# A change to a kernel

A Trainium2 kernel in Tile for eight cores. Each change is traced through the code before it is run; then its result is given, and at the end why.

## The reference

~~~python
import jax, jax.numpy as jnp
from jax import lax
import numpy as np
D_MODEL = 1024
BATCH = 1
SEQ = 512
DEPTH = 1
D_RNN = 1280
N_RNN_BLOCKS = 10
RNN_BLOCK = D_RNN // N_RNN_BLOCKS
RNN_CONV_WIDTH = 4
LRU_C = 8.0
N_HEADS = 8
HEAD_DIM = 128
D_ATTN = N_HEADS * HEAD_DIM
Q_BLOCK = 128
D_FF = 3 * D_MODEL
FFN_CONV_WIDTH = 3
RMS_EPS = 1e-6
SPLIT_SIZES = (D_RNN, D_RNN, D_ATTN, D_ATTN, D_ATTN, N_HEADS, 2 * D_MODEL)
D_IN = sum(SPLIT_SIZES)
N_MOD = 6
kernel_name = "hybrid_rglru_fox_convffn_adaln"
def rmsnorm(x, g):
    xf = x.astype(jnp.float32)
    y = xf * lax.rsqrt(jnp.mean(xf * xf, axis=-1, keepdims=True) + RMS_EPS)
    return (y * g.astype(jnp.float32)).astype(x.dtype)
def modulate(h, shift, scale):
    return h * (1 + scale[:, None, :]) + shift[:, None, :]
def causal_dwconv(x, w, b):
    K = w.shape[0]
    S = x.shape[1]
    xp = jnp.pad(x, ((0, 0), (K - 1, 0), (0, 0)))
    y = b
    for k in range(K):
        y = y + xp[:, k:k + S, :] * w[k]
    return y
def block_diag_linear(x, w, b):
    B, S, _ = x.shape
    xb = x.reshape(B, S, N_RNN_BLOCKS, RNN_BLOCK)
    return jnp.einsum('bsnc,ncd->bsnd', xb, w).reshape(B, S, D_RNN) + b
def rg_lru(x, w_a, b_a, w_i, b_i, lam):
    r = jax.nn.sigmoid(block_diag_linear(x, w_a, b_a)).astype(jnp.float32)
    i = jax.nn.sigmoid(block_diag_linear(x, w_i, b_i))
    log_a = -LRU_C * r * jax.nn.softplus(-lam.astype(jnp.float32))
    a = jnp.exp(log_a)
    mult = jnp.sqrt(-jnp.expm1(2.0 * log_a))
    u = mult * (i * x).astype(jnp.float32)
    def combine(left, right):
        a_l, b_l = left
        a_r, b_r = right
        return a_l * a_r, a_r * b_l + b_r
    _, h = lax.associative_scan(combine, (a, u), axis=1)
    return h.astype(x.dtype)
def forgetting_attention(q, k, v, log_f):
    B, S, H, Dh = q.shape
    F = jnp.cumsum(log_f, axis=1).transpose(0, 2, 1)
    qh = (q * (Dh ** -0.5)).transpose(0, 2, 1, 3)
    kh = k.transpose(0, 2, 1, 3)
    vh = v.transpose(0, 2, 1, 3)
    outs = []
    for blk in range(S // Q_BLOCK):
        q0 = blk * Q_BLOCK
        q1 = q0 + Q_BLOCK
        s = jnp.einsum('bhqd,bhkd->bhqk', qh[:, :, q0:q1], kh[:, :, :q1],
                       preferred_element_type=jnp.float32)
        s = s + F[:, :, q0:q1, None] - F[:, :, None, :q1]
        mask = (q0 + jnp.arange(Q_BLOCK))[:, None] >= jnp.arange(q1)[None, :]
        s = jnp.where(mask, s, -jnp.inf)
        p = jax.nn.softmax(s, axis=-1)
        outs.append(jnp.einsum('bhqk,bhkd->bhqd', p.astype(vh.dtype), vh[:, :, :q1]))
    o = jnp.concatenate(outs, axis=2)
    return o.transpose(0, 2, 1, 3).reshape(B, S, H * Dh)
def setup_float32(seed: int = 0) -> dict:
    key = jax.random.key(0)
    ks = iter(jax.random.split(key, 40))
    nrm = lambda shape, s: jax.random.normal(next(ks), shape, jnp.float32) * s
    L = DEPTH
    a0 = jax.random.uniform(next(ks), (L, D_RNN), jnp.float32, 0.9, 0.999)
    return {
        "x": nrm((BATCH, SEQ, D_MODEL), 1.0),
        "c": nrm((BATCH, D_MODEL), 1.0),
        "w_ada": nrm((L, D_MODEL, N_MOD * D_MODEL), D_MODEL ** -0.5),
        "b_ada": nrm((L, N_MOD * D_MODEL), 0.01),
        "g_norm1": 1.0 + nrm((L, D_MODEL), 0.02),
        "w_in": nrm((L, D_MODEL, D_IN), D_MODEL ** -0.5),
        "w_rnn_conv": nrm((L, RNN_CONV_WIDTH, D_RNN), RNN_CONV_WIDTH ** -0.5),
        "b_rnn_conv": nrm((L, D_RNN), 0.01),
        "w_lru_a": nrm((L, N_RNN_BLOCKS, RNN_BLOCK, RNN_BLOCK), RNN_BLOCK ** -0.5),
        "b_lru_a": nrm((L, D_RNN), 0.01),
        "w_lru_i": nrm((L, N_RNN_BLOCKS, RNN_BLOCK, RNN_BLOCK), RNN_BLOCK ** -0.5),
        "b_lru_i": nrm((L, D_RNN), 0.01),
        "lru_lambda": jnp.log(a0) - jnp.log1p(-a0),
        "b_fgate": 3.0 + nrm((L, N_HEADS), 0.1),
        "w_proj_rnn": nrm((L, D_RNN, D_MODEL), D_RNN ** -0.5),
        "w_proj_attn": nrm((L, D_ATTN, D_MODEL), D_ATTN ** -0.5),
        "w_out": nrm((L, D_MODEL, D_MODEL), D_MODEL ** -0.5),
        "g_norm2": 1.0 + nrm((L, D_MODEL), 0.02),
        "w_ffn_up": nrm((L, D_MODEL, 2 * D_FF), D_MODEL ** -0.5),
        "w_ffn_conv": nrm((L, FFN_CONV_WIDTH, D_FF), FFN_CONV_WIDTH ** -0.5),
        "b_ffn_conv": nrm((L, D_FF), 0.01),
        "w_ffn_down": nrm((L, D_FF, D_MODEL), D_FF ** -0.5),
        "w_ada_final": nrm((D_MODEL, 2 * D_MODEL), D_MODEL ** -0.5),
        "b_ada_final": nrm((2 * D_MODEL,), 0.01),
        "g_final": 1.0 + nrm((D_MODEL,), 0.02),
    }
def reference_float32(x, c, w_ada, b_ada, g_norm1, w_in, w_rnn_conv, b_rnn_conv, w_lru_a, b_lru_a,
              w_lru_i, b_lru_i, lru_lambda, b_fgate, w_proj_rnn, w_proj_attn, w_out, g_norm2,
              w_ffn_up, w_ffn_conv, b_ffn_conv, w_ffn_down, w_ada_final, b_ada_final, g_final):
    B, S, _ = x.shape
    c_act = jax.nn.silu(c)
    split_idx = [int(v) for v in np.cumsum(SPLIT_SIZES)[:-1]]
    for l in range(DEPTH):
        mod = c_act @ w_ada[l] + b_ada[l]
        shift1, scale1, gate1, shift2, scale2, gate2 = jnp.split(mod, N_MOD, axis=-1)
        h = modulate(rmsnorm(x, g_norm1[l]), shift1, scale1)
        z = h @ w_in[l]
        xr, gr, q, k, v, fl, mg = jnp.split(z, split_idx, axis=-1)
        xr = causal_dwconv(xr, w_rnn_conv[l], b_rnn_conv[l])
        hr = rg_lru(xr, w_lru_a[l], b_lru_a[l], w_lru_i[l], b_lru_i[l], lru_lambda[l])
        y_rnn = jax.nn.gelu(gr, approximate=True) * hr
        log_f = jax.nn.log_sigmoid(fl.astype(jnp.float32) + b_fgate[l].astype(jnp.float32))
        y_attn = forgetting_attention(q.reshape(B, S, N_HEADS, HEAD_DIM),
                                      k.reshape(B, S, N_HEADS, HEAD_DIM),
                                      v.reshape(B, S, N_HEADS, HEAD_DIM), log_f)
        g_r, g_a = jnp.split(jax.nn.sigmoid(mg), 2, axis=-1)
        merged = g_r * (y_rnn @ w_proj_rnn[l]) + g_a * (y_attn @ w_proj_attn[l])
        x = x + gate1[:, None, :] * (merged @ w_out[l])
        h = modulate(rmsnorm(x, g_norm2[l]), shift2, scale2)
        gf, uf = jnp.split(h @ w_ffn_up[l], 2, axis=-1)
        gf = causal_dwconv(gf, w_ffn_conv[l], b_ffn_conv[l])
        y_ffn = (jax.nn.gelu(gf, approximate=True) * uf) @ w_ffn_down[l]
        x = x + gate2[:, None, :] * y_ffn
    shift_f, scale_f = jnp.split(c_act @ w_ada_final + b_ada_final, 2, axis=-1)
    return modulate(rmsnorm(x, g_final), shift_f, scale_f)
_drawn_inputs = setup_float32
def setup_float32(seed=0):
    import zlib
    import numpy as np
    out = dict(_drawn_inputs(seed))
    spreads = {}
    factors = {'b_ada': 3.691,
     'g_norm1': 5.088,
     'b_rnn_conv': 8.0,
     'b_lru_a': 35.389,
     'b_lru_i': 31.582,
     'b_fgate': 64.0,
     'g_norm2': 4.952,
     'b_ffn_conv': 37.322,
     'b_ada_final': 5.46,
     'g_final': 9.714}
    for name, (base, spread) in spreads.items():
        noise = np.random.default_rng([zlib.crc32(name.encode()), seed]).standard_normal(out[name].shape)
        drawn = base * np.exp(spread * noise) if base else spread * noise
        out[name] = __import__('jax').numpy.asarray(drawn.astype(out[name].dtype))
    for name, factor in factors.items():
        out[name] = (out[name] * factor).astype(out[name].dtype)
    return out
def setup_inputs():
    return {k: jnp.asarray(v).astype(jnp.bfloat16) for k, v in setup_float32(0).items()}
def reference(**inputs):
    out = reference_float32(**{k: v.astype(jnp.float32) for k, v in inputs.items()})
    return jax.tree.map(lambda v: v.astype(jnp.bfloat16), out)
~~~

## The kernel

This version passes the check below. Parts that the changes do not touch are left out, as marked.

~~~python
import concourse.bass as bass
from concourse import mybir
BF = mybir.dt.bfloat16
F32 = mybir.dt.float32
ALU = mybir.AluOpType
ACT = mybir.ActivationFunctionType
EPS = 1e-6
def input_shard_spec():
    return {}
def kernel(tc, ins, outs):
    nc = tc.nc
    V, S, P, T, Y = nc.vector, nc.scalar, nc.gpsimd, nc.tensor, nc.sync
    G = [list(range(8))]
    ds = bass.ds
    out = outs[0]
    EN = mybir.EngineType
    with (
        tc.sbuf_pool(name="w", bufs=1) as wp,
        tc.sbuf_pool(name="a", bufs=1) as ap_,
        tc.psum_pool(name="ps", bufs=6) as psp,
        tc.psum_pool(name="pq", bufs=2) as psq,
    ):
        def wt(shape, name, dt=BF):
            return wp.tile(shape, dt, name=name)
        def at0(shape, name, dt=BF):
            return ap_.tile(shape, dt, name=name)
        def et(shape, name, dt=BF):
            return ep.tile(shape, dt, name=name)
        def pst(shape=(128, 512), dt=F32):
            return psp.tile(list(shape), dt, name="ps", tag="ps")
# ... lines 31 to 37 stand in the diff
        mt_g = at0([128, 8, 64], "mt_g")
        mod2 = at0([128, 8, 4], "mod2", F32)
        h2x = [at0([128, 8, 4, 64], f"h2x{i}") for i in range(2)]
        mod3 = at0([128, 8, 2], "mod3", F32)
        dn_g = [at0([128, 8, 256], f"dn_g{h}") for h in range(2)]
        o_g = [at0([128, 8, 256], f"o_g{h}") for h in range(2)]
        ms = tc.manual_schedule(engines={EN.PE, EN.Activation, EN.SP, EN.DVE})
        ms.__enter__()
        ident = wt([128, 192], "ident")
        P.memset(ident[:], 0.0)
        P.affine_select(out=ident[:], in_=ident[:], compare_op=ALU.not_equal, fill=1.0, base=0,
                        pattern=[[-1, 192]], channel_multiplier=1)
        cst = wt([128, 4], "cst", F32)
        P.memset(cst[:, 0:1], EPS)
        P.memset(cst[:, 1:2], 0.25000003)
        P.memset(cst[:, 2:4], 1.0)
        ones = wt([128, 128], "ones")
        P.memset(ones[:], 1.0)
        tri = wt([128, 512], "tri")
        P.memset(tri[:], 1.0)
        P.affine_select(out=tri[:], in_=tri[:], compare_op=ALU.is_ge, fill=0.0, base=0,
                        pattern=[[1, 512]], channel_multiplier=-1)
        cmn = wt([128, 128], "cmn")
        P.memset(cmn[:], 0.0)
        P.affine_select(out=cmn[:], in_=cmn[:], compare_op=ALU.is_ge, fill=-1e30, base=0,
                        pattern=[[-1, 128]], channel_multiplier=1)
        dmy = wt([128, 8], "dmy", F32)
        dmi = [0]
        def table(func):
            S.activation(dmy[:, dmi[0]:dmi[0] + 1], cst[:, 2:3], func)
            dmi[0] += 1
        pid = Y.partition_id()
        vid = V.partition_id()
        s4 = pid // 4
        mb = pid + 1 + s4
        lloc = (pid % 4) * 16
        lbase = s4 * 640 + lloc
        vs4 = vid // 4
        vmb = vid + 1 + vs4
        vloc = (vid % 4) * 16
        prm1 = wt([16, 128], "prm1")
        S.dma_start(out=prm1[0:8, :], in_=ins["c"].rearrange("o (r p) -> (o r) p", p=128))
        S.dma_start(out=prm1[8:16, :], in_=ins["g_norm1"].rearrange("o (r p) -> (o r) p", p=128))
        table(ACT.Tanh)
        prm2 = wt([80, 128], "prm2")
        P.dma_start(out=prm2[0:40, :], in_=ins["w_rnn_conv"].rearrange("o k (b p) -> (o k b) p", p=128))
        for i, nm in enumerate(("b_rnn_conv", "b_lru_a", "b_lru_i", "lru_lambda")):
            P.dma_start(out=prm2[40 + 10 * i:50 + 10 * i, :], in_=ins[nm].rearrange("o (b p) -> (o b) p", p=128))
        xs = wt([64, 1024], "xs")
        Y.dma_start(out=xs[:], in_=ins["x"][0, ds(pid * 64, 64), :])
        wada = ins["w_ada"].rearrange("o (k p) n -> p (o k) n", p=128)
        wa1 = wt([128, 8, 256], "wa1")
        Y.dma_start(out=wa1[:], in_=wada[:, :, ds(pid * 256, 256)])
        prmb = wt([2, 128], "prmb")
        Y.dma_start(out=prmb[:], in_=ins["b_ada"][:, ds(pid * 256, 256)].rearrange("o (r p) -> (o r) p", p=128))
        win = ins["w_in"].rearrange("o (k p) n -> p (o k) n", p=128)
        def lw(name, off, n):
            t = wt([128, 8, n], name)
# ... lines 96 to 108 stand in the diff
        for i, nm in ((0, "w_lru_a"), (1, "w_lru_i")):
            wsrc = ins[nm].rearrange("o b c d -> c (o b) d")
            Y.dma_start(out=wlm[:, i, :], in_=wsrc[:, ds(mb, 1), :].rearrange("c b d -> c (b d)"))
            Y.dma_start(out=wll[:, i, 0:128], in_=wsrc[:, ds(s4 * 5, 1), :].rearrange("c b d -> c (b d)"))
        wk = lw("wk", pid * 128 + 3584, 128)
        wv = lw("wv", pid * 128 + 4608, 128)
        wgm = lw("wgm", mb * 128 + 1280, 128)
        wmg = wt([128, 2, 8, 128], "wmg")
        for j in range(2):
            Y.dma_start(out=wmg[:, j, :, :], in_=win[:, :, ds(pid * 128 + 5640 + 1024 * j, 128)])
        wpr = wt([128, 8, 128], "wpr")
        wprs = ins["w_proj_rnn"].rearrange("o (k p) n -> p (o k) n", p=128)
        for i in range(2):
            Y.dma_start(out=wpr[:, 4 * i:4 * i + 4, :], in_=wprs[:, 5 * i + 1:5 * i + 5, ds(pid * 128, 128)])
        wpl = wt([128, 2, 128], "wpl")
        for a in range(2):
            Y.dma_start(out=wpl[64 * a:64 * a + 64, :, :],
                        in_=ins["w_proj_rnn"][0, a * 640:a * 640 + 128, ds(pid * 128, 128)].rearrange("(j p) n -> p j n", j=2))
        wpa = wt([128, 8, 128], "wpa")
        Y.dma_start(out=wpa[:], in_=ins["w_proj_attn"].rearrange("o (k p) n -> p (o k) n", p=128)[:, :, ds(pid * 128, 128)])
        prm3 = wt([40, 128], "prm3")
        P.memset(prm3[:], 0.0)
        Y.dma_start(out=prm3[0:4, :], in_=ins["b_ada"][:, ds(pid * 512 + 2048, 512)].rearrange("o (r p) -> (o r) p", p=128))
        Y.dma_start(out=prm3[4:6, :], in_=ins["b_ada_final"][ds(pid * 256, 256)].rearrange("(r p) -> r p", p=128))
        wa2 = wt([128, 8, 512], "wa2")
        for i in range(2):
            Y.dma_start(out=wa2[:, 4 * i:4 * i + 4, :], in_=wada[:, 4 * i:4 * i + 4, ds(pid * 512 + 2048, 512)])
        Y.dma_start(out=prm3[8:16, :], in_=ins["g_norm2"].rearrange("o (r p) -> (o r) p", p=128))
        Y.dma_start(out=prm3[16:24, :], in_=ins["g_final"].rearrange("(r p) -> r p", p=128))
        wo = wt([128, 8, 1024], "wo")
        for i in range(4):
            Y.dma_start(out=wo[:, 2 * i:2 * i + 2, :], in_=ins["w_out"].rearrange("o (k p) n -> p (o k) n", p=128)[:, 2 * i:2 * i + 2, :])
            if i < 3:
                Y.dma_start(out=prm3[24 + 3 * i:27 + 3 * i, :], in_=ins["w_ffn_conv"][0, i:i + 1, ds(pid * 384, 384)].rearrange("o (r p) -> (o r) p", p=128))
            else:
                Y.dma_start(out=prm3[33:36, :], in_=ins["b_ffn_conv"][:, ds(pid * 384, 384)].rearrange("o (r p) -> (o r) p", p=128))
        wup = [wt([128, 8, 384], f"wup{i}") for i in range(2)]
        wups = ins["w_ffn_up"].rearrange("o (k p) n -> p (o k) n", p=128)
        for k in range(2):
            for i in range(2):
                Y.dma_start(out=wup[i][:, 4 * k:4 * k + 4, :], in_=wups[:, 4 * k:4 * k + 4, ds(pid * 384 + 3072 * i, 384)])
        wdn = wt([128, 3, 1024], "wdn")
        Y.dma_start(out=wdn[:], in_=ins["w_ffn_down"].rearrange("o (k p) n -> p (o k) n", p=128)[:, ds(pid * 3, 3), :])
        wa3 = wt([128, 8, 256], "wa3")
        Y.dma_start(out=wa3[:], in_=ins["w_ada_final"].rearrange("(k p) n -> p k n", p=128)[:, :, ds(pid * 256, 256)])
# ... lines 154 to 160 stand in the diff
                sm = cc.sems[sem_i[0]]
                sem_i[0] += 1
                cc.remote_dma_broadcast_einops(dst, src, remote_sem=sm, **kw)
                cc.wait_inc(sm, 16, acquire=acq)
            def warm(n):
# ... lines 166 to 171 stand in the diff
            T.transpose(pt[:], prm1[:], ident[0:16, 0:16])
            th = at0([128, 8], "th", F32)
            S.activation(th[:], pt[:, 0:8], ACT.Tanh, scale=0.5)
            table(ACT.Sqrt)
            pr1 = at0([128, 16], "pr1", F32)
            V.tensor_copy(pr1[:], pt[:])
            cs = at0([128, 8], "cs", F32)
            V.scalar_tensor_tensor(cs[:], th[:], 1.0, pr1[:, 0:8], ALU.add, ALU.mult)
            csil = at0([128, 8, 2], "csil")
            V.tensor_copy(csil[:, :, 0], cs[:])
            V.tensor_tensor(csil[:, :, 1], cs[:], csil[:, :, 0], ALU.subtract)
            def gemv(pm, j, w):
                for k in range(8):
                    T.matmul(pm[:, j, :], w(k), csil[:, k, :], start=k == 0, stop=k == 7)
            def bc(v, n, m=8):
                return v.unsqueeze(2).to_broadcast([128, m, n])
            px = pst([128, 8, 64], BF)
            for k in range(8):
                T.transpose(px[:, k, :], xs[:, k * 128:(k + 1) * 128], ident[0:64, 0:64])
            sq1 = et([128, 8, 64], "sq1")
            S.activation(sq1[:], px[:], ACT.Square)
# ... lines 193 to 217 stand in the diff
            V.tensor_copy(pr2a[:], pt2[:].rearrange("p (q b) -> p q b", b=10))
            pr2 = at0([128, 16], "pr2", F32)
            V.tensor_copy(pr2[:, 0:8].unsqueeze(2), pr2a[:, :, ds(vmb, 1)])
            V.tensor_copy(pr2[:, 8:16].unsqueeze(2), pr2a[:, :, ds(vs4 * 5, 1)])
            plb = at0([128, 3], "plb")
            V.tensor_copy(plb[:], pr2[:, 13:16])
            wl96 = wt([128, 96], "wl96")
            V.tensor_copy(wl96[:, 64:96].rearrange("p (j r) -> p j r", j=2),
                          ident[:, ds(vloc, 128)].rearrange("p (j r) -> p j r", j=2)[:, :, 0:16])
            psl = psu([32, 3])
            T.matmul(psl[:], wl96[:, 64:96], plb[:], start=True, stop=True)
            prl = at0([32, 3], "prl", F32)
            V.tensor_copy(prl[:], psl[:])
            hba = at0([128, 2], "hba", F32)
            V.tensor_scalar(hba[:], pr2[:, 5:7], 0.5, None, ALU.mult)
            hbl = at0([32, 2], "hbl", F32)
            V.tensor_scalar(hbl[:], prl[:, 0:2], 0.5, None, ALU.mult)
            sp = at0([128, 1], "sp", F32)
# ... lines 236 to 259 stand in the diff
            def zmm(w, n=128):
                ps = pst()
                zmm_p(ps, w, range(8), n)
                return ps
            def conv_rnn(ps, i, E):
                xp = et([128, 515], f"xp{i}")
                P.memset(xp[:, 0:3], 0.0)
                S.activation(xp[:, 3:515], ps[:], ACT.Copy)
                acc = et([128, 512], f"xacc{i}", F32)
                xc = et([128, 512], f"xc{i}")
                tap = lambda k: pr2[:, 8 * i + k:8 * i + k + 1]
                E.tensor_scalar(acc[:], xp[:, 3:515], tap(3), pr2[:, 8 * i + 4:8 * i + 5], ALU.mult, ALU.add)
                for k in (2, 1):
                    E.scalar_tensor_tensor(acc[:], xp[:, k:k + 512], tap(k), acc[:], ALU.mult, ALU.add)
                E.scalar_tensor_tensor(xc[:], xp[:, 0:512], tap(0), acc[:], ALU.mult, ALU.add)
                return xc
            pxm, pxl = pst(), pst()
            for ks in (range(4), range(4, 8)):
                zmm_p(pxm, lambda k: wxm[:, k, :], ks)
                zmm_p(pxl, lambda k: wxl[:, k, :], ks)
            xcm = conv_rnn(pxm, 0, V)
            pgl = pst([128, 4, 33])
            for t in range(4):
                for k in range(8):
                    T.matmul(pgl[:, t, :], hk(k)[:, t * 128:t * 128 + 128], wgf[:, k, :], start=k == 0, stop=k == 7)
            fz = at0([128, 4], "fz", F32)
            V.tensor_scalar(fz[:], pgl[:, :, 32], bflf[:], None, ALU.add)
            xcl = conv_rnn(pxl, 1, V)
            S.activation(fz[:], fz[:], ACT.Softplus, scale=-1.0)
            table(ACT.Exp)
            lfh = at0([128, 4, 2], "lfh")
            V.tensor_scalar(lfh[:, :, 0], fz[:], -1.0, None, ALU.mult)
            V.scalar_tensor_tensor(lfh[:, :, 1], fz[:], -1.0, lfh[:, :, 0], ALU.mult, ALU.subtract)
            glr = et([128, 4, 32], "glr", F32)
            V.tensor_copy(glr[:], pgl[:, :, 0:32])
            V.tensor_copy(wl96[:, 0:64].rearrange("p (i j r) -> p i j r", i=2, j=2),
                          wll[:, :, ds(vloc, 128)].rearrange("p i (j r) -> p i j r", j=2)[:, :, :, 0:16])
            qT = et([128, 512], "qT")
            kT = et([128, 512], "kT")
            pq_ = zmm(lambda k: wq[:, k, :])
            S.activation(qT[:], pq_[:], ACT.Copy, scale=float(128 ** -0.5))
            pF = psu()
            for t in range(4):
                for s in range(2):
                    T.matmul(pF[:, t * 128:512], lfh[:, t, s:s + 1].to_broadcast([128, 128]), tri[:, 0:512 - t * 128],
                             start=(t == 0 and s == 0), stop=(t == 3 and s == 1), skip_group_check=True)
            Fs = et([128, 512], "Fs", F32)
            S.activation(Fs[:], pF[:], ACT.Copy)
            def rnn_a(n, xc_src, ga, gi, i, hb, c_):
                ta = et([n, 512], f"ta{i}", F32)
                ti = et([n, 512], f"ti{i}")
                av = et([n, 512], f"av{i}", F32)
                a2 = et([n, 512], f"a2{i}", F32)
                S.activation(ta[:], ga, ACT.Tanh, scale=0.5, bias=hb[:, 0:1])
                S.activation(ti[:], gi, ACT.Tanh, scale=0.5, bias=hb[:, 1:2])
                S.activation(av[:], ta[:], ACT.Exp, scale=c_[:, 0:1], bias=c_[:, 0:1])
                v = et([n, 512], f"v{i}")
                P.tensor_tensor(a2[:], av[:], av[:], ALU.mult)
                P.tensor_tensor(v[:], ti[:], xc_src, ALU.mult)
                P.tensor_tensor(v[:], v[:], xc_src, ALU.add)
                return n, av, a2, v, i
            def rnn_b(n, av, a2, v, i):
                S.activation(a2[:], a2[:], ACT.Sqrt, scale=-0.25, bias=cst[0:n, 1:2])
                V.tensor_tensor(a2[:], a2[:], v[:], ALU.mult)
                h = et([n, 512], f"h{i}")
                V.tensor_tensor_scan(h[:], av[:], a2[:], 0.0, ALU.mult, ALU.add)
                return h
            pga = pst()
            T.matmul(pga[:], wlm[:, 0, :], xcm[:], start=True, stop=True)
            pgi = pst()
            T.matmul(pgi[:], wlm[:, 1, :], xcm[:], start=True, stop=True)
            rm = rnn_a(128, xcm[:], pga[:], pgi[:], 0, hba, ch)
            pk_ = zmm(lambda k: wk[:, k, :])
            V.tensor_copy(kT[:], pk_[:])
            pv_ = pst()
            def vmm(ts):
                for t in ts:
                    for k in range(8):
                        T.matmul(pv_[:, t * 128:(t + 1) * 128], hk(k)[:, t * 128:t * 128 + 128], wv[:, k, :],
                                 start=k == 0, stop=k == 7)
            vmm((0, 1))
            mx = at0([128, 4], "mx", F32)
            nmx = at0([128, 4], "nmx", F32)
            sm = at0([128, 4], "sm", F32)
            PT = et([128, 4, 512], "PT")
            pbs, dgs = {}, {}
            vt = et([128, 4, 128], "vt")
            for t in (3, 2, 1, 0):
                n = 128 * (t + 1)
                sc_p = pst()
                T.matmul(sc_p[:, 0:n], qT[:, t * 128:(t + 1) * 128], kT[:, 0:n], start=True, stop=False, skip_group_check=True)
                T.matmul(sc_p[:, n - 128:n], ident[:, 0:128], cmn[:], start=False, stop=True, skip_group_check=True)
                sc = et([128, n], f"sc{t}", F32)
                V.tensor_tensor_reduce(sc[:], sc_p[:, 0:n], Fs[:, 0:n], 1.0, -3.0e38, ALU.subtract, ALU.max, mx[:, t:t + 1])
                V.tensor_scalar(nmx[:, t:t + 1], mx[:, t:t + 1], -1.0, None, ALU.mult)
                pb = et([128, n], f"pb{t}")
                S.activation(pb[:], sc[:], ACT.Exp, bias=nmx[:, t:t + 1], accum_out=sm[:, t:t + 1])
                pbs[t] = pb
            vmm((2, 3))
            pl_ = pst()
            T.matmul(pl_[0:96, :], wl96[:], xcl[:], start=True, stop=True)
            V.tensor_copy(vt[:].rearrange("p a b -> p (a b)"), pv_[:])
            for t in (3, 2, 1, 0):
                V.reciprocal(sm[:, t:t + 1], sm[:, t:t + 1])
                dg = et([128, 128], f"dg{t}")
                V.tensor_scalar(dg[:], ident[:, 0:128], sm[:, t:t + 1], None, ALU.mult)
                dgs[t] = dg
            xol = et([32, 512], "xol")
            S.activation(xol[:], pl_[64:96, :], ACT.Copy)
            rl = rnn_a(32, xol[:], pl_[0:32, :], pl_[32:64, :], 1, hbl, chl)
            pgr = zmm(lambda k: wgm[:, k, :])
            for t in (3, 2, 1, 0):
                n = 128 * (t + 1)
                tp = pst()
                for kt in range(t + 1):
                    T.matmul(tp[:, kt * 128:(kt + 1) * 128], pbs[t][:, kt * 128:(kt + 1) * 128], dgs[t][:], start=True, stop=True)
                V.tensor_copy(PT[:, 0:t + 1, t * 128:(t + 1) * 128], tp[:, 0:n].rearrange("p (a b) -> p a b", b=128))
            hm = rnn_b(*rm)
            tg = et([128, 2, 512], "tg")
            pg0 = zmm(lambda k: wmg[:, 0, k, :])
            py = psu()
            for t in range(4):
                for kt in range(t + 1):
                    T.matmul(py[:, t * 128:(t + 1) * 128], vt[:, kt, :], PT[:, kt, t * 128:(t + 1) * 128], start=kt == 0, stop=kt == t)
            yaT = et([128, 512], "yaT")
            V.tensor_copy(yaT[:], py[:])
            xch(ya_g[:], yaT[:], [ya_g[:]], repeat="R p f -> S p R f")
            hl = rnn_b(*rl)
            gm = et([128, 512], "gm")
            S.activation(gm[:], pgr[:], ACT.Gelu_apprx_tanh)
            gl = et([128, 4, 32], "gl")
            S.activation(gl[:], glr[:], ACT.Gelu_apprx_tanh)
            yrT = et([128, 512], "yrT")
            V.tensor_tensor(yrT[:], gm[:], hm[:], ALU.mult)
            xch(yr_g[:], yrT[:], [yr_g[:]], repeat="R p f -> S p R f")
            pgt = psu([32, 512], BF)
            for t in range(4):
                T.transpose(pgt[:, t * 128:(t + 1) * 128], gl[:, t, :], ident[:, 0:128])
            ylT = et([32, 512], "ylT")
            V.tensor_tensor(ylT[:], pgt[:], hl[:], ALU.mult)
            for j in range(2):
                xch(yl_g[j][:], ylT[16 * j:16 * j + 16, :], [yl_g[j][:]], repeat="R p f -> S (R p) f")
            pg1 = zmm(lambda k: wmg[:, 1, k, :])
            S.activation(tg[:, 0, :], pg0[:], ACT.Tanh, scale=0.5)
            S.activation(tg[:, 1, :], pg1[:], ACT.Tanh, scale=0.5)
            table(ACT.Sqrt)
            pt3 = psu([128, 40], BF)
            T.transpose(pt3[:], prm3[:], ident[0:40, 0:40])
            pr3 = at0([128, 40], "pr3", F32)
            V.tensor_copy(pr3[:], pt3[:])
            pm2 = psu([128, 4, 2])
            for j in range(4):
                gemv(pm2, j, lambda k: wa2[:, k, j * 128:(j + 1) * 128])
            m2 = at0([128, 4], "m2", F32)
            V.scalar_tensor_tensor(m2[:], pm2[:, :, 0], 0.5, pr3[:, 0:4], ALU.mult, ALU.add)
            V.scalar_tensor_tensor(m2[:], pm2[:, :, 1], 0.5, m2[:], ALU.mult, ALU.add)
            xch(mod2[:], m2[:], [mod2[:]], repeat="R p c -> S p R c")
            mav = mod2[:].rearrange("p r c -> p (r c)")
            pr = pst()
            for k in range(8):
                T.matmul(pr[:], wpr[:, k, :], yr_g[:, k, :], start=k == 0, stop=False)
            for j in range(2):
                T.matmul(pr[:], wpl[:, j, :], yl_g[j][:], start=False, stop=j == 1)
            mr = et([128, 512], "mr", F32)
            V.scalar_tensor_tensor(mr[:], tg[:, 0, :], 1.0, pr[:], ALU.add, ALU.mult)
            pa = [pst([128, 256]) for _ in range(2)]
            ma = et([128, 512], "ma", F32)
            mt = et([128, 512], "mt")
            for h in range(2):
                hs_ = slice(h * 256, h * 256 + 256)
                for k in range(8):
                    T.matmul(pa[h][:], wpa[:, k, :], ya_g[:, k, hs_], start=k == 0, stop=k == 7)
                V.scalar_tensor_tensor(ma[:, hs_], tg[:, 1, hs_], 1.0, pa[h][:], ALU.add, ALU.mult)
                V.tensor_tensor(mt[:, hs_], ma[:, hs_], mr[:, hs_], ALU.add)
            xch(mt_g[:], mt[:], [mt_g[:]], rearrange="R p (S t) -> S p R t", sizes={"t": 64})
            g1h = at0([128, 8], "g1h", F32)
            V.tensor_scalar(g1h[:], mav[:, 0:8], 0.5, None, ALU.mult)
            s2 = at0([128, 8], "s2", F32)
            V.scalar_tensor_tensor(s2[:], mav[:, 16:24], 1.0, pr3[:, 8:16], ALU.add, ALU.mult)
            ep_cm.__exit__(None, None, None)
            lp_cm = tc.sbuf_pool(name="late", bufs=1, reuse_waits="tile")
            lp = lp_cm.__enter__()
            def at(shape, name, dt=BF):
                return lp.tile(shape, dt, name=name)
            warm(6)
            po = [pst([128, 4, 64]) for _ in range(2)]
            x1 = at([128, 8, 64], "x1", F32)
            sq2 = at([128, 8, 64], "sq2")
            for kh in range(1):
                for m in range(8):
                    for k in range(8):
                        T.matmul(po[m // 4][:, m % 4, :], wo[:, k, m * 128:(m + 1) * 128], mt_g[:, k, :], start=k == 0, stop=k == 7,
                                 skip_group_check=True)
            for m in range(8):
                V.scalar_tensor_tensor(x1[:, m, :], po[m // 4][:, m % 4, :], g1h[:, m:m + 1], xoT[:, m, :], ALU.mult, ALU.add)
                if m % 2:
                    S.activation(sq2[:, m - 1:m + 1, :], x1[:, m - 1:m + 1, :], ACT.Square)
            pn2 = psu([128, 64])
            for k in range(8):
                T.matmul(pn2[:], ones[:], sq2[:, k, :], start=k == 0, stop=k == 7)
            x1s = at([128, 8, 64], "x1s", F32)
            V.tensor_tensor(x1s[:], x1[:], bc(s2[:], 64), ALU.mult)
            r2 = at([128, 64], "r2", F32)
            S.activation(r2[:], pn2[:], ACT.Sqrt, scale=1.0 / 1024, bias=cst[:, 0:1])
            table(ACT.Gelu_apprx_tanh)
            V.reciprocal(r2[:], r2[:])
            for i in range(2):
                xx = x1s[:, 4 * i:4 * i + 4, :]
                h2s = at([128, 4, 64], f"h2s{i}")
                V.tensor_tensor(xx, xx, r2[:].unsqueeze(1).to_broadcast([128, 4, 64]), ALU.mult)
                V.tensor_tensor(h2s[:], xx, bc(mav[:, 8 + 4 * i:12 + 4 * i], 64, 4), ALU.add)
                xch(h2x[i][:].rearrange("p r k t -> p r (k t)"), h2s[:].rearrange("p k t -> p (k t)"), [h2x[i][:]],
                    repeat="R p f -> S p R f")
            x1h = at([128, 8, 64], "x1h")
            V.tensor_copy(x1h[:], x1[:])
            x1l = at([128, 8, 64], "x1l")
            V.tensor_tensor(x1l[:], x1[:], x1h[:], ALU.subtract)
            warm(8)
            yf = at([128, 3, 512], "yf")
            def up(pp, i, j, ks):
                for k in ks:
                    T.matmul(pp[:].rearrange("p (a b) -> p a b", b=64), wup[i][:, k, j * 128:(j + 1) * 128],
                             h2x[k // 4][:, :, k % 4, :], start=k == 0, stop=k == 7)
            def conv_ffn(j, pgf):
                gf = at([128, 514], f"gf{j}")
                P.memset(gf[:, 0:2], 0.0)
                acc = at([128, 512], f"facc{j}", F32)
                tap = lambda k: pr3[:, 24 + 3 * k + j:25 + 3 * k + j]
                S.activation(gf[:, 2:514], pgf[:], ACT.Copy)
                S.activation(acc[:], pgf[:], ACT.Identity, scale=tap(2), bias=pr3[:, 33 + j:34 + j])
                V.scalar_tensor_tensor(acc[:], gf[:, 1:513], tap(1), acc[:], ALU.mult, ALU.add)
                V.scalar_tensor_tensor(acc[:], gf[:, 0:512], tap(0), acc[:], ALU.mult, ALU.add)
# ... lines 492 to 506 left out
            table(ACT.Sqrt)
            pm3 = psu([128, 2, 2])
            for j in range(2):
                gemv(pm3, j, lambda k: wa3[:, k, j * 128:(j + 1) * 128])
            m3 = at([128, 2], "m3", F32)
            V.scalar_tensor_tensor(m3[:], pm3[:, :, 0], 0.5, pr3[:, 4:6], ALU.mult, ALU.add)
            V.scalar_tensor_tensor(m3[:], pm3[:, :, 1], 0.5, m3[:], ALU.mult, ALU.add)
            xch(mod3[:], m3[:], [mod3[:]], repeat="R p c -> S p R c")
            mfv = mod3[:].rearrange("p r c -> p (r c)")
            sf = at([128, 8], "sf", F32)
            V.scalar_tensor_tensor(sf[:], mfv[:, 8:16], 1.0, pr3[:, 16:24], ALU.add, ALU.mult)
            def yfv(k, h):
                return yf[:, k, :].rearrange("p (s h t) -> p s h t", h=2, t=32)[:, :, h, :]
            def down(h, early):
                dst = at([128, 8, 8, 32], f"dst{h}")
                pds = [None] * 4
                def dmm(m2_, ks):
                    for mm in range(2):
                        m = 2 * m2_ + mm
                        for k in ks:
                            T.matmul(pds[m2_][:, mm], wdn[:, k, m * 128:(m + 1) * 128], yfv(k, h), start=k == 0, stop=k == 2,
                                     skip_group_check=True)
                def evac(m2_):
                    for mm in range(2):
# ... lines 531 to 533 left out
                        else:
                            S.activation(dst[:, :, m, :], pds[m2_][:, mm], ACT.Copy, scale=mav[:, 24 + m:25 + m])
# ... lines 536 to 547 left out
                xch(dn_g[h][:], dst[:].rearrange("p s m t -> p s (m t)"), [dn_g[h][:]], rearrange="R p S f -> S p R f")
            down(0, False)
            down(1, False)
            for h in range(2):
# ... lines 552 to 565 left out
                S.activation(rf[:], pn[:], ACT.Sqrt, scale=1.0 / 1024, bias=cst[:, 0:1])
                V.reciprocal(rf[:], rf[:])
                V.tensor_tensor(x2[:], x2[:], rf[:].unsqueeze(1).to_broadcast([128, 8, 32]), ALU.mult)
                xf = at([128, 8, 32], f"xf{h}")
                V.tensor_tensor(xf[:], x2[:], bc(mfv[:, 0:8], 32), ALU.add)
# ... lines 571 to 577 left out
                xch(o_g[h][:], os_[:], [o_g[h][:]], repeat="R p f -> S p R f")
                for c in range(4):
                    (Y if c % 2 else S).dma_start(
# ... lines 581 to 584 left out
~~~

## The check

Each version is built for the chip and then run in the instruction-level simulator with its race detector on. The run must end, and the outputs must be finite and agree with the reference within bounds. A version can fail by a data race, a semaphore race, a deadlock, NaN or inf, wrong values, a read of memory that it has not written, or a refusal by the build. The simulator fills memory that was never written with NaN and refuses most reads of bytes that still belong to an earlier tile. Tile gives a tile its slot at its first write; tiles of one tag take their slots in the order in which the code first writes them, while other ready work may be reordered; a deadlock over slots is found when the kernel is built. The race detector takes semaphore waits and drains, with what follows from them, as order. Queue order serves between TensorE's matmuls and transposes, except in the row-tile case below; on another engine it does not order a compute instruction's write after an earlier compute instruction's read, whatever the distance. It also counts as data races, when nothing orders them, two engines on one PSUM bank and 32-partition quadrant, reads included; two matmuls from different row tiles of one tiling mode into one bank and quadrant; and two Pool instructions in which different Q7 cores both read or both write the same 16 partitions, the cores being counted from each operand's start partition. A wait on an engine's compute instruction covers its earlier compute instructions. Most reads of SBUF or PSUM bytes last written under another tensor's name are refused, padding included.

## Change 1, to the kernel above

~~~diff
--- before.py
+++ after.py
@@ -31,7 +31,7 @@
         def psu(shape=(128, 512), dt=F32):
             return psq.tile(list(shape), dt, name="pq", tag="pq")
         mod1 = at0([128, 8, 2], "mod1", F32)
-        hx = [at0([128, 4, 8, 64], f"hx{i}") for i in range(2)]
+        hx = [at0([128, 2, 8, 64], f"hx{i}") for i in range(4)]
         ya_g = at0([128, 8, 512], "ya_g")
         yr_g = at0([128, 8, 512], "yr_g")
         yl_g = [at0([128, 512], f"yl_g{j}") for j in range(2)]
@@ -96,13 +96,13 @@
             Y.dma_start(out=t[:], in_=win[:, :, ds(off, n)])
             return t
         wxm = lw("wxm", mb * 128, 128)
-        wxl = lw("wxl", s4 * 640, 128)
         wgf = wt([128, 8, 33], "wgf")
         for j in range(2):
             Y.dma_start(out=wgf[:, :, 16 * j:16 * j + 16], in_=win[:, :, ds(lbase + 1280 + 64 * j, 16)])
         Y.dma_start(out=wgf[:, :, 32:33], in_=win[:, :, ds(pid + 5632, 1)])
         bfl = wt([128, 1], "bfl")
         Y.dma_start(out=bfl[:], in_=ins["b_fgate"][0:1, ds(pid, 1)].to_broadcast([128, 1]))
+        wxl = lw("wxl", s4 * 640, 128)
         wq = lw("wq", pid * 128 + 2560, 128)
         wlm = wt([128, 2, 128], "wlm")
         wll = wt([128, 2, 192], "wll")
@@ -154,7 +154,7 @@
         with tc.collective(
             replica_groups=G,
             shared_outs=[t[:] for t in (mod1, *hx, ya_g, yr_g, *yl_g, mt_g, mod2, *h2x, mod3, *dn_g, *o_g)],
-            sems=16,
+            sems=18,
         ) as cc:
             sem_i = [0]
             def xch(dst, src, acq, **kw):
@@ -166,6 +166,8 @@
                 pw = psu()
                 for i in range(n):
                     T.matmul(pw[:], ones[:], tri[:], start=True, stop=True)
+            def gate(ap):
+                V.memset(ap, 0.0)
             ep_cm = tc.sbuf_pool(name="early", bufs=1)
             ep = ep_cm.__enter__()
             pt = psu([128, 16], BF)
@@ -193,25 +195,40 @@
             pn1 = psu([128, 64])
             for k in range(8):
                 T.matmul(pn1[:], ones[:], sq1[:, k, :], start=k == 0, stop=k == 7)
-            r1 = et([128, 64], "r1", F32)
-            S.activation(r1[:], pn1[:], ACT.Sqrt, scale=1.0 / 1024, bias=cst[:, 0:1])
-            table(ACT.Softplus)
-            V.reciprocal(r1[:], r1[:])
-            xn = et([128, 8, 64], "xn", F32)
-            V.tensor_tensor(xn[:], px[:], r1[:].unsqueeze(1).to_broadcast([128, 8, 64]), ALU.mult)
-            xoT = at0([128, 8, 64], "xoT")
-            S.activation(xoT[:], px[:], ACT.Copy)
             pb_ = psu([128, 2], BF)
             T.transpose(pb_[:], prmb[:], ident[0:2, 0:2])
-            bcr = at0([128, 2], "bcr", F32)
-            V.tensor_copy(bcr[:], pb_[:])
             pm = psu([128, 2, 2])
             for j in range(2):
                 gemv(pm, j, lambda k: wa1[:, k, j * 128:(j + 1) * 128])
+            warm(8)
+            r1 = et([128, 64], "r1", F32)
+            S.activation(r1[:], pn1[:], ACT.Sqrt, scale=1.0 / 1024, bias=cst[:, 0:1])
+            xoT = at0([128, 8, 64], "xoT")
+            S.activation(xoT[:], px[:], ACT.Copy)
+            V.reciprocal(r1[:], r1[:])
+            bcr = at0([128, 2], "bcr", F32)
+            V.tensor_copy(bcr[:], pb_[:])
             m1 = at0([128, 2], "m1", F32)
             V.scalar_tensor_tensor(m1[:], pm[:, :, 0], 0.5, bcr[:], ALU.mult, ALU.add)
             V.scalar_tensor_tensor(m1[:], pm[:, :, 1], 0.5, m1[:], ALU.mult, ALU.add)
             xch(mod1[:], m1[:], [mod1[:]], repeat="R p c -> S p R c")
+            gate(wgf[:, 0:1, 32:33])
+            xn = et([128, 8, 64], "xn", F32)
+            V.tensor_tensor(xn[:], px[:], r1[:].unsqueeze(1).to_broadcast([128, 8, 64]), ALU.mult)
+            m1v = mod1[:].rearrange("p r c -> p (r c)")
+            s1 = at0([128, 8], "s1", F32)
+            V.scalar_tensor_tensor(s1[:], m1v[:, 8:16], 1.0, pr1[:, 8:16], ALU.add, ALU.mult)
+            for i in range(4):
+                hs = et([128, 2, 64], f"hs{i}")
+                for kk in range(2):
+                    k = 2 * i + kk
+                    if i % 2:
+                        S.activation(hs[:, kk, :], xn[:, k, :], ACT.Identity, scale=s1[:, k:k + 1], bias=m1v[:, k:k + 1])
+                    else:
+                        V.tensor_scalar(hs[:, kk, :], xn[:, k, :], s1[:, k:k + 1], m1v[:, k:k + 1], ALU.mult, ALU.add)
+                xch(hx[i][:], hs[:].rearrange("p k t -> p (k t)"), [hx[i][:]], repeat="R p (k t) -> S p k R t", sizes={"k": 2})
+            gate(wxl[:, 0:1, 0:1])
+            table(ACT.Softplus)
             pt2 = psu([128, 80], BF)
             T.transpose(pt2[:], prm2[:], ident[0:80, 0:80])
             pr2a = at0([128, 8, 10], "pr2a")
@@ -236,24 +253,14 @@
             S.activation(sp[:], pr2[:, 7:8], ACT.Softplus, scale=-1.0)
             spl = at0([32, 1], "spl", F32)
             S.activation(spl[:], prl[:, 2:3], ACT.Softplus, scale=-1.0)
-            m1v = mod1[:].rearrange("p r c -> p (r c)")
-            s1 = at0([128, 8], "s1", F32)
-            V.scalar_tensor_tensor(s1[:], m1v[:, 8:16], 1.0, pr1[:, 8:16], ALU.add, ALU.mult)
-            for i in range(2):
-                hs = et([128, 4, 64], f"hs{i}")
-                for kk in range(4):
-                    k = 4 * i + kk
-                    V.tensor_scalar(hs[:, kk, :], xn[:, k, :], s1[:, k:k + 1], m1v[:, k:k + 1], ALU.mult, ALU.add)
-                xch(hx[i][:], hs[:].rearrange("p k t -> p (k t)"), [hx[i][:]], repeat="R p (k t) -> S p k R t", sizes={"k": 4})
             ch = at0([128, 1], "ch", F32)
             V.tensor_scalar(ch[:], sp[:], -4.0, None, ALU.mult)
             chl = at0([32, 1], "chl", F32)
             V.tensor_scalar(chl[:], spl[:], -4.0, None, ALU.mult)
             bflf = at0([128, 1], "bflf", F32)
             V.tensor_copy(bflf[:], bfl[:])
-            warm(9)
             def hk(k):
-                return hx[k // 4][:, k % 4, :, :].rearrange("p a b -> p (a b)")
+                return hx[k // 2][:, k % 2, :, :].rearrange("p a b -> p (a b)")
             def zmm_p(ps, w, ks, n=128):
                 for k in ks:
                     T.matmul(ps[0:n, :], w(k), hk(k), start=k == 0, stop=k == 7)
~~~

### Trace

1. The hunks in order.
   - `hx` becomes four tiles `[128, 2, 8, 64]` instead of two `[128, 4, 8, 64]`.
   - The `wxl` load moves after the `wgf` and `bfl` loads.
   - `sems` goes from 16 to 18.
   - A helper `gate(ap)` does `V.memset(ap, 0.0)`.
   - The `r1`, `xoT`, `bcr` and `m1` block is reordered, with `pb_`, `pm` and `warm(8)` ahead of it on PE.
   - The modulation loop moves up to four trips, alternating V and S.
   - `gate` is called on `wgf[:, 0:1, 32:33]` and on `wxl[:, 0:1, 0:1]`.
   - `table(ACT.Softplus)` moves down, `warm(9)` goes, and `hk` indexes by 2.

2. Do the `hx` shapes and indices hold? Old bytes per partition are 2 x 4·8·64·2 = 8192, and new bytes are 4 x 2·8·64·2 = 8192. Trip i=0 covers k=0,1, i=1 covers k=2,3, and i=3 covers k=6,7. The source `hs` flattens to 128 columns as (k=2, t=64) and lands as p, 2, R=8, 64. `hx[k // 2][:, k % 2, :, :]` for k=5 gives `hx[2][:, 1]`, which flattens to 512 columns. Indices agree.

3. Are there enough semaphores? Each `xch` takes `cc.sems[sem_i[0]]` and increments once. The calls are mod1 1, hx 4 (5), ya 6, yr 7, yl 9, mod2 10, mt 11, h2x 13, mod3 14, dn 16, o 18. The last index is 17, inside 18. Every exchange has its own semaphore.

4. Can the two `pq` slots deadlock? The first writes run `pt` slot 0, `pn1` slot 1, `pb_` slot 0, `pm` slot 1, `pw` slot 0, `pt2` slot 1.
   - `pb_` needs the readers of `pt`, which are `th` on ACT and `pr1` on DVE; both stand earlier.
   - `pm` needs `pn1` released by the `r1` activation. ACT reaches it after `sq1` and needs only the `pn1` matmuls, which precede `pm` on PE.
   - `pw` in `warm(8)` needs `bcr`. DVE reaches it after the reciprocal of `r1`, and neither needs `pw`.
   - `pt2` needs the two `m1` reads of `pm`, which follow `bcr`.
   Each wait points to work whose own inputs come from earlier PE instructions, so there is no cycle.

5. Is there a PSUM conflict on `px`? ACT reads it for `xoT` and DVE reads it for `xn`, in one bank. The Trainium skill's PSUM page counts even two reads by different engines as a collision. Tile orders two engines on one bank of a tensor, so `xn` follows `xoT`. `pb_`, `pm`, `pn1` and `pw` take only two banks, in succession after releases, and neither bank belongs to `px`.

6. Are the new ACT operands legal? `S.activation(hs[:, kk, :], xn[:, k, :], ACT.Identity, scale=s1[:, k:k + 1], bias=m1v[:, k:k + 1])` takes fp32 `[128, 1]` operands from SBUF, which the engine accepts. `s1` and `xn` are written by V just above. `mod1` arrives under `acquire` before either engine reads it. The kernel's `mav` is an exchanged tile read by both V and S in the same way, at `g1h` and in `evac`. Identity is a filler function, so the Softplus load may come after it. The `sp` and `spl` activations still follow `table(ACT.Softplus)`.

7. What does `gate(wgf[:, 0:1, 32:33])` do? The column is filled by `Y.dma_start(out=wgf[:, :, 32:33], ...)`, earlier in code. The memset is a later write of the same bytes, so Tile makes it wait for that DMA and it lands on top. It is no mere wait: for k=0, all 128 partitions of the forget-gate column become 0. `pgl[:, :, 32]` then loses input channels 0 to 127.

8. Does that loss reach the output? `b_fgate` is about 3·64 = 192. With `g_norm1` near 5, the logit `fl` has a spread of about 6, so `fz` stays far above 100 with or without the missing eighth. `S.activation(fz[:], fz[:], ACT.Softplus, scale=-1.0)` gives essentially 0 either way. This overwrite is masked by the inputs.

9. What does `gate(wxl[:, 0:1, 0:1])` do? `wxl` is loaded by `lw("wxl", s4 * 640, 128)`, before the memset in code and not reloaded in the printed lines. The memset waits for the DMA and then zeroes row block k=0 of column 0. Its first reader, `zmm_p(pxl, lambda k: wxl[:, k, :], ks)`, comes afterwards and reads the zeros. Reads and writes are ordered, so there is no race.

10. Is this one masked too? Row 0 of `pxl` is RNN channel `s4*640`, that is 0 or 640, and loses 128 of 1024 products. Its relative error is about sqrt(1/8), or 35%.
   - `xcl` feeds `wl96` columns 0 to 63, so the gate inputs of every local channel in blocks 0 and 5 shift by about 2·0.09 = 0.2.
   - Columns 64 to 95 pass channel 0 itself to `xol` on the cores with `vloc` 0, where it is multiplied into `v`, scanned into `hl` and sent as `ylT`.
   No saturation hides it: `xcl` enters linearly, and the recurrence carries the error over all tokens.

11. How large is it at the end? Two of 1280 channels wrong by 35% give about 1.4% of the RNN branch, and the gate shifts on 256 channels add a similar share. That branch is large beside attention because of the GELU product. The error then passes `wpr`/`wpl`, `wo`, the FFN product and the final norm, with a few percent expected and larger outliers. The numerical bound of the check is not printed, so this remains an estimate.

12. Do the remaining places hold? `bflf` still reads `bfl` after its load. The 2-byte memsets go to SBUF on VectorE, which is legal. The matmul reads of `wgf` and `wxl` wait on the memsets, and the memsets wait only on DMAs issued from SP before the collective. Removing `warm(9)` drops only a `pq` tile that nothing reads.

13. Weighing: slots, semaphores, indices and ordering close. Both `gate` calls certainly overwrite loaded weights on every schedule. The first is hidden by the saturated forget gate; the second changes finite values in `pxl` with no masking line. The forecast is finite but wrong values, with a pass possible only if the bounds are wide enough for an error of a few percent.

Verdict before the run: it gives wrong values (chance of passing: 27 in 100).

### Result

The version gave wrong values.

~~~text
AssertionError: relative error 2.206000e-02 > 2e-2
assert 0.022059997150120345 < 0.02
~~~

## Trying a fix

Steps 9 to 11 found it, beside step 7's twin: relative error 2.206e-02 against 2e-2 is the few-percent loss expected from `gate(wxl[:, 0:1, 0:1])`. The helper needs the wait without the zeros; an in-place copy in `gate` mends both calls.

~~~diff
--- before.py
+++ after.py
@@ -168,5 +168,5 @@
                     T.matmul(pw[:], ones[:], tri[:], start=True, stop=True)
             def gate(ap):
-                V.memset(ap, 0.0)
+                V.tensor_copy(ap, ap)
             ep_cm = tc.sbuf_pool(name="early", bufs=1)
             ep = ep_cm.__enter__()
~~~

The copy still waits for each load, and bf16 to bf16 returns every weight unchanged. It writes the same bytes at the same places as the memset, so slots, space and waits stay as in the version that ran to its end. The added read follows the DMA's write under the same wait. The one doubt is how much of 0.02206 is ordinary bf16 rounding, which the passing kernel kept under 2e-2. Chance of passing: 92 in 100.

The patched version passed the check.

The run confirms that the loads with both in-place copies meet the bound; the patched version was not run on a chip. It cures the fault and gives up nothing of the change: each `gate` still makes V wait for its load, and the matmuls for V. No run separated the two calls, so 2.206e-02 is not shown to be the loss from `wxl` alone; it also holds ordinary rounding. No other printed place needs mending.

## Why change 1 failed

The rule that decides the case is program order on the same bytes: Tile puts a later write after an earlier one, so a dummy write placed after a load replaces what was loaded. No race arises, and a chip would compute with the same zeroed weights. Before the change there was no `gate`, and no printed line wrote to `wxl` or to that column of `wgf` after its load.

The trace in hindsight. Step 9 decided it: the memset of `wxl` follows its load and precedes its first reader. Step 10's sqrt(1/8), about 0.35, recounts, as does step 11's sqrt(2/1280)·0.35, about 1.4%. Step 11 was an estimate made without the bound; the result settles that doubt at 2.2% against 2%. Step 8's masking of the `wgf` fault is argued from the inputs and was not run separately.

To carry over. When a change adds a dummy write to force a wait on a load, check where the load stands in program order: if the load comes first, the write waits for it and must keep every loaded byte that is still to be read, or the dummy value replaces the data, race-free; if the load comes later, the write does not wait for it, and the load waits for the write instead.
